# A change to a kernel

A Trainium2 kernel in raw Bass. Each change is traced through the code before it is run; then its result is given, and at the end why.

## The inputs

From the reference program:

~~~python
D_MODEL = 1024
BATCH = 1
SEQ = 256
DEPTH = 2
GRID_W = 64
HEAD_DIM = 64
A_Q_HEADS = 8
A_KV_HEADS = 2
A_GROUP = A_Q_HEADS // A_KV_HEADS
B_HEADS = 4
B_V_DIM = 2 * HEAD_DIM
A_WIDTH = A_Q_HEADS * HEAD_DIM
B_WIDTH = B_HEADS * B_V_DIM
A_Q_COLS = A_Q_HEADS * HEAD_DIM
A_KV_COLS = A_KV_HEADS * HEAD_DIM
B_QK_COLS = 2 * B_HEADS * HEAD_DIM
B_V_COLS = B_HEADS * B_V_DIM
IN_COLS = A_Q_COLS + 2 * A_KV_COLS + 2 * B_QK_COLS + B_V_COLS
N_BRANCH = 2
D_FF = 2816
Q_BLOCK = 128
ROPE_THETA = 10000.0
ROPE_AXIS_DIM = HEAD_DIM // 2
N_ADA = 9
EPS = 1e-6
CTX_LEN = 256
MIX_HALF = D_MODEL // 2
RET_HEADS = 4
RET_DV = MIX_HALF // RET_HEADS
RET_DK = RET_DV // 2
RET_DECAY_BASE = 5
GLA_HEADS = 4
GLA_DV = MIX_HALF // GLA_HEADS
GLA_DK = GLA_DV // 2
GLA_GATE_RANK = 16
GLA_GATE_TAU = 16.0
SCAN_CHUNK = 64
RET_QK = RET_HEADS * RET_DK
RET_V = RET_HEADS * RET_DV
GLA_QK = GLA_HEADS * GLA_DK
GLA_V = GLA_HEADS * GLA_DV
ATT_HEAD_DIM = 64
ATT_Q_HEADS = D_MODEL // ATT_HEAD_DIM
def setup_inputs(seed=0):
    out = dict(first_inputs(seed))
    for name, value in second_inputs(seed + 1).items():
        if name != "x":
            out[name + "_2"] = value
    return out
def setup_inputs(seed=0):
    import zlib
    import numpy as np
    out = dict(_drawn_inputs(seed))
    spreads = {}
    factors = {'ada_b': 4.479,
     'norm_g': 7.278,
     'qk_g': 8.0,
     'lam_p': 8.0,
     'subln_g': 8.0,
     'b_gate': 24.742,
     'final_g': 2.777,
     'ev_gla_gk_b_2': 8.0,
     'ev_gla_norm_g_2': 91.068,
     'od_sink_2': 34.157,
     'ev_ret_theta_2': 6.468}
    for name, (base, spread) in spreads.items():
        noise = np.random.default_rng([zlib.crc32(name.encode()), seed]).standard_normal(out[name].shape)
        drawn = base * np.exp(spread * noise) if base else spread * noise
        out[name] = __import__('jax').numpy.asarray(drawn.astype(out[name].dtype))
    for name, factor in factors.items():
        out[name] = (out[name] * factor).astype(out[name].dtype)
    return out
~~~

## The kernel

This version passes the check below. Parts that the changes do not touch are left out, as marked.

~~~python
from contextlib import ExitStack
import numpy as np
import concourse.bass as bass
from concourse import mybir
F32 = mybir.dt.float32
F32R = mybir.dt.float32r
ALU = mybir.AluOpType
ACT = mybir.ActivationFunctionType
AX_X = mybir.AxisListType.X
P = 128
T = 256
D = 1024
KB = D // P
# ... lines 14 to 24 left out
def shape_constants():
    i = np.arange(P)
    t = np.arange(T)
    ident = np.eye(P)
# ... lines 29 to 71 left out
        self.sem, self.name, self.book, self.count = sem, name, book, 0
# ... lines 73 to 80 left out
    def at(self, key):
        if self.book["known"]:
            return self.book[self.name, key]
        return 1
def program(nc, A, out_ap, book):
    ctx = ExitStack()
    with ctx:
        def sb(name, shape, dt=F32):
            return ctx.enter_context(nc.sbuf_tensor(name, shape, dt))
        def sem(name):
            return ctx.enter_context(nc.semaphore(name))
# ... lines 92 to 100 left out
        hid = sb("hid", [P, 3, 2, T])
        resx = sb("resx", [P, KB, T])
        resc = sb("resc", [P, KB, T])
        nraw = sb("nraw", [P, KB, T])
# ... lines 105 to 107 left out
        pcol = sb("pcol", [P, 512])
        cact = sb("cact", [P, 3, KB])
# ... lines 110 to 112 left out
        R = ctx.enter_context(nc.psum_tensor("R", [P, 4, 512], F32))
# ... lines 114 to 117 left out
        ident, ones = K("ident"), K("ones")
# ... lines 119 to 122 left out
        def part(at, blocks, width=T):
            return arena[:, at * 256:at * 256 + blocks * width].rearrange("p (b t) -> p b t", b=blocks)
        rows, row_at, nrow = [], {}, 0
        def add_rows(name, ap, r):
            nonlocal nrow
            row_at[name] = nrow
            done = 0
            while done < r:
                g, o = (nrow + done) // P, (nrow + done) % P
                k = min(r - done, P - o)
                rows.append((g, o, k, 0, P, ap[done:done + k, :]))
                done += k
            nrow += r
# ... lines 136 to 144 stand in the diff
                r = nrow
                for half in range(2):
                    rows.append((r // P, r % P, 1, 64 * half, 64, A["qk_g"][l, i:i + 1, :]))
                row_at["qk_g", l, i] = r
                nrow += 1
        add_rows("subln_g", A["subln_g"], 2)
        add_rows("b_gate", flat(A["b_gate"], "l d"), 32)
        add_rows("final_g", A["final_g"].rearrange("(r c) -> r c", c=P), 8)
        add_rows("gla_g", A["ev_gla_norm_g_2"], 1)
        add_rows("ada_b", flat(A["ada_b"], "l d"), 144)
        add_rows("b_mod", flat(A["b_mod_2"], "l d"), 96)
        add_rows("ln_g", flat(A["ln_g_2"], "l i d"), 32)
        add_rows("ln_b", flat(A["ln_b_2"], "l i d"), 32)
        groups = (nrow + P - 1) // P
        assert groups * P <= 512
        def pc(name, k=0, n=1):
            a = row_at[name] + k
            return pcol[:, a:a + n]
# ... lines 163 to 173 left out
        stat = ecol[:, 80:160]
        def ada(l, v):
            return (A["ada_w"], l, v, 0, row_at["ada_b"] + 72 * l + 8 * v, ("ada", l, v))
        def wmod(l, v, which):
            return (A["w_mod_2"], l, v, which, row_at["b_mod"] + 48 * l + 8 * v, ("mod", l, v, which))
        MODS = {
# ... lines 180 to 186 left out
            "evx": ([wmod(1, 0, 2), wmod(1, 1, 2)], []),
# ... lines 188 to 190 left out
        for phase in MODS:
            mod_first[phase] = m
            for v in MODS[phase][0] + MODS[phase][1]:
                mod_col[v[5]] = m
                m += 1
        NMOD = m
        def mc(key, k=0, n=1):
            a = mod_col[key] * KB + k
# ... lines 199 to 205 stand in the diff
                  ("odc", 2), ("odx", 6), ("odo", 4), ("M1", 32)]
        first, n = {}, 0
        for name, k in PHASES:
# ... lines 209 to 215 left out
        ff0 = {name: i for i, name in enumerate(("F0", "F1", "F2", "F3", "Mc", "M0", "M1"))}
# ... lines 217 to 219 left out
        mod_step = sem("mod_step")
        mod_turned = sem("mod_turned")
        mod_taken = sem("mod_taken")
# ... lines 223 to 228 stand in the diff
        out_landed = sem("out_landed")
        pe_out = signal("pe_out")
        act_out = signal("act_out")
        dve_out = signal("dve_out")
# ... lines 233 to 237 left out
        hidp = hid[:].rearrange("p s f t -> p (s f) t")
        words = lambda ap: ap.rearrange("p b t -> p (b t)")
        rstd = hid[:, 2, 1, :]
        EVEN = {
# ... lines 242 to 252 left out
            "sp": [words(part(4 + 2 * i, 2)).rearrange("p (c e) -> p c e", c=4) for i in range(2)],
# ... lines 254 to 258 left out
            "vtok": part(24, 4), "p": [part(28 + 4 * i, 2, 512) for i in range(2)],
            "pt": [part(36 + 4 * i, 4) for i in range(2)],
        }
        one_block = lambda at: part(at, 1)[:, 0, :]
# ... lines 263 to 268 stand in the diff
        stats_of = lambda key: STATS.get(key, alone)
        EVEN_ORDER = (0, 1, 2, 3, 4, 5, 6, 7, 10, 11, 8, 9)
        MLP_LN = {"Mc": ("lx0", resx), "M0": ("lc1", resc)}
        EVEN_LN = {"c": ("n6", resx), "x": ("lc0", resc)}
        block = ctx.enter_context(nc.Block())
        @block.sync
        def _(sp):
            sp.wait_ge(dve_out.sem, dve_out.at("rows_clear0"))
            for g, o, k, c0, w, src in rows:
                sp.dma_start(arena[o:o + k, g * P + c0:g * P + c0 + w], src).then_inc(param_landed, 16)
            small = arena[0:1, 1024:1024 + 16 + 8 + 512]
            sp.dma_start(small[:, 0:16], A["od_sink_2"]).then_inc(param_landed, 16)
            sp.dma_start(small[:, 16:24], A["ev_ret_theta_2"].rearrange("a b c -> a (b c)")).then_inc(param_landed, 16)
            sp.dma_start(small[:, 24:536], A["lam_p"].rearrange("a b c -> (a b c)").rearrange("(a c) -> a c", a=1)).then_inc(param_landed, 16)
            def load(n, src, i=0, shape=(8, 256)):
                if n >= RING or not isinstance(i, int):
                    sp.wait_ge(lo_done, START + n - RING + 1 + 6 * i)
                dst = stage[:, n % RING, :].rearrange("p (a b) -> p a b", a=shape[0])
                sp.dma_start(dst, src).then_inc(chunk_landed[n % RING], 16)
# ... lines 288 to 292 left out
            def table_load(which, after):
                sp.wait_ge(*after)
                a = BASE_W + which * TABLE_W
                sp.dma_start(table[:], A["const"][:, a:a + TABLE_W]).then_inc(table_landed.sem, table_landed.dma(which))
            def ffn(name, l, i):
                n = first[name]
                g, u, d = A["ffn_wg"][l, i], A["ffn_wu"][l, i], A["ffn_wd"][l, i]
                load(n, cols(g, 0))
                load(n + 1, cols(u, 0))
                with sp.Fori(0, BODIES) as b:
# ... lines 303 to 307 left out
            def mlp(name, l):
                n = first[name]
                w1, w2 = A["mlp_w1_2"][l], A["mlp_w2_2"][l]
                load(n, cols(w1, 0))
                with sp.Fori(0, BODIES) as b:
# ... lines 313 to 319 left out
            def mixer(l):
                linear(f"in{l}", A["w_in"][l], 9)
                linear(f"gate{l}", A["w_gate"][l], 8)
                n = first[f"out{l}"]
                for c in range(2):
                    load(n + c, cols(A["w_ba"][l], c, 512), 0, (4, 512))
                for c in range(2):
                    load(n + 2 + c, cols(A["w_bb"][l], c, 512), 0, (4, 512))
                for c in range(4):
                    load(n + 4 + c, cols(A["w_o"][l], c))
            def even_small(which):
                sp.wait_ge(dve_out.sem, dve_out.at(("even_free", which)))
                e = EVEN
                key = lrw_landed
# ... lines 334 to 341 stand in the diff
            mixer(1)
            ffn("F3", 1, 1)
            table_load(1, (dve_out.sem, dve_out.at("table_free")))
            ev = A["ev_w_in_2"][0]
# ... lines 346 to 349 left out
            linear("evoc", A["ev_w_out_2"][0], 4)
            even_small("x")
            for c in range(12):
                load(first["evx"] + c, cols(ev, EVEN_ORDER[c]))
            linear("evox", A["ev_w_out_2"][0], 4)
            mlp("Mc", 0)
            mlp("M0", 0)
            linear("odc", A["od_w_qkv_2"][0], 2, 4)
            linear("odx", A["od_w_qkv_2"][0], 6)
            linear("odo", A["od_w_out_2"][0], 4)
            mlp("M1", 1)
            for a in range(2):
                sp.wait_ge(act_out.sem, act_out.at(("out", a)))
                sp.dma_start(out_ap[0, a * P:(a + 1) * P, :], words(part(4 * a, 4))).then_inc(out_landed, 16)
            sp.wait_ge(out_landed, 32)
        @block.gpsimd
        def _(pool):
            def mod_load(m, w, l, v, i=0):
                for q in range(4):
                    c = 4 * m + q
                    if c >= 2:
                        pool.wait_ge(mod_step, 2 * (c - 1) + 8 * i)
                    src = w[l].rearrange("(k p) n -> p k n", p=P)[:, 2 * q:2 * q + 2, bass.ds(v * 1024, 1024)]
                    pool.dma_start(modw[:, c % 2, :].rearrange("p (a b) -> p a b", a=2), src).then_inc(mod_landed[c % 2], 16)
            for phase, (single, loop) in MODS.items():
                m = mod_first[phase]
# ... lines 376 to 382 left out
        def _(pe):
# ... lines 384 to 419 left out
            def down_chunk(n, slot, i, opens, ends=None):
                pe.wait_ge(lo_done, START + n + 1 + 6 * i)
                for d in range(8):
# ... lines 423 to 428 left out
                    if ends in MODS and d == 5:
                        turn_mod(ends, mod_first[ends] + len(MODS[ends][0]) + len(MODS[ends][1]) - 1)
                last.then_inc(chunk_used, 1)
            def ffn(name):
# ... lines 433 to 449 left out
                with pe.Fori(0, BODIES) as b:
                    for j in range(2):
                        up_gate(1 + j, n + 2 + 3 * j, b)
                        up(1 + j, n + 3 + 3 * j, b)
                        if j == 0:
                            turn_mod(name, m, b)
# ... lines 456 to 461 left out
            def mlp(name):
# ... lines 463 to 479 left out
                with pe.Fori(0, BODIES) as b:
                    for j in range(3):
                        up(1 + j, n + 1 + 2 * j, b)
                        if j == 0 and m is not None:
                            turn_mod(name, m, b)
                        down(j, n + 2 + 2 * j, b)
                down(15, n + 31)
            def turn_mod(phase, m, i=0, banks=None):
                banks = R[:, 2:4, :] if banks is None else banks
                pe.wait_ge(mod_step, 8 * (m + 1) + 8 * i)
# ... lines 490 to 496 stand in the diff
                if key == "n6":
                    pe.wait_ge(dve_out.sem, dve_out.at((key, "res", 3)))
                if key in ("lx0", "lc1"):
                    pe.wait_ge(dve_out.sem, dve_out.at((key, "centered", 3)))
                for h in range(4):
                    pe.wait_ge(act_out.sem, act_out.at((key, "sq", h)))
                    for k in range(2 * h, 2 * h + 2):
                        last = mm(out, ones, src[:, k, :], start=k == 0, stop=k == 7, skip_group_check=True)
                last.then_inc(pe_out.sem, pe_out.next((key, "sum")))
            def mean_sums(key, src):
                if key in ("lc0", "lx1"):
                    pe.wait_ge(dve_out.sem, dve_out.at((key, "res", 3)))
                for k in range(8):
                    if k % 2 == 0:
                        pe.wait_ge(dve_out.sem, dve_out.at((key, "res", k // 2)))
                    last = mm(stats_of(key)[3], ones, src[:, k, :], start=k == 0, stop=k == 7, skip_group_check=True)
                last.then_inc(pe_out.sem, pe_out.next((key, "mean")))
            def rms_stat(key):
                column_sums(key)
                if key != "n0":
                    keep_warm(R[:, 1, :], 22)
            def ln_stat(key, res):
                mean_sums(key, res)
                column_sums(key)
                if key != "lx3":
                    keep_warm(R[:, 2, :], 36)
            def transpose(out, src, n=P):
# ... lines 524 to 548 stand in the diff
                n = first[f"in{l}"]
                proj = part(0, 18)
                first_chunk(n, R[:, 0, :], ("in", l))
                qk_banks = ((0, 2, Y[:, 0, :]), (2, 2, Y[:, 1, :]), (4, 1, R[:, 3, 0:T]))
                for c in range(9):
# ... lines 554 to 557 left out
                    if c == 3:
                        for g, (a, w, bank) in enumerate(qk_banks):
                            pe.wait_ge(act_out.sem, act_out.at(("hsq", l, g)))
                            mm(bank, K("blk"), words(part(18, 5)[:, a:a + w, :]), start=True, stop=True) \
                                .then_inc(pe_out.sem, pe_out.next(("hsum", l, g)))
                    if c == 4:
                        turn_mod(f"in{l}", mod_first[f"in{l}"], banks=Y[:, 2:4, :])
                    if c == 5:
                        for g, (a, w, bank) in enumerate(qk_banks):
# ... lines 567 to 569 left out
                    if c == 7:
                        pe.wait_ge(dve_out.sem, dve_out.at(("roped", l, 2)))
                        for e, sel in enumerate(("sel_even", "sel_odd")):
# ... lines 573 to 575 left out
                pe.wait_ge(act_out.sem, act_out.at(("kdup", l)))
# ... lines 577 to 586 left out
                turned = nraw[:].rearrange("p b t -> p (b t)")
                pt_a = turned[:, 0:1024].rearrange("p (h k q) -> p h k q", h=2, k=2)
                pt_d = turned[:, 1024:1536].rearrange("p (k q) -> p k q", k=2)
                prob = lambda s: (part(41, 2), hid[:, 0, :, :]) if s % 2 == 0 else (hid[:, 1, :, :], hid[:, 2, :, :])
                def scores(s):
                    hp, qt = s // 2, s % 2
                    if s >= 2:
                        pe.wait_ge(act_out.sem, act_out.at(("exp", l, s - 2)))
# ... lines 595 to 633 left out
                for s in range(8):
                    scores(s)
                    if s == 0:
                        pe.wait_ge(act_out.sem, act_out.at(("vtok", l)))
# ... lines 638 to 651 left out
                for c in range(4):
# ... lines 653 to 667 left out
                    if c == 0:
                        pe.wait_ge(act_out.sem, act_out.at(("osq", l)))
# ... lines 670 to 676 left out
            def even(which):
                e = EVEN
                proj, vtok = e["proj"], e["vtok"]
                E = EVEN
# ... lines 681 to 687 left out
                for c in range(12):
# ... lines 689 to 705 left out
                    if c == 2:
                        pe.wait_ge(act_out.sem, act_out.at(("lr", which)))
# ... lines 708 to 714 left out
                if which == "x":
                    pe.wait_ge(mod_taken, mod_first["evx"] + 2)
                pe.wait_ge(drained.sem, drained.at(("ev", which, 11)))
                pe.wait_ge(act_out.sem, act_out.at(("la", which)))
# ... lines 719 to 728 left out
                def decays(u):
                    kind, blk, d = u // 4, (u // 2) % 2, u % 2
                    if kind == 1:
                        pe.wait_ge(dve_out.sem, dve_out.at(("la", which)))
                        if u >= 5:
                            pe.wait_ge(act_out.sem, act_out.at(("ee", which, u - 1)))
# ... lines 735 to 757 left out
                def states(u):
                    kind, blk, b = u // 4, (u // 2) % 2, u % 2
                    pe.wait_ge(drained.sem, drained.at(("ke", which, u)))
                    if u == 0:
                        pe.wait_ge(act_out.sem, act_out.at(("vt", which)))
# ... lines 763 to 796 left out
                def norm_sums(p):
                    pe.wait_ge(act_out.sem, act_out.at(("osq", which, p)))
# ... lines 799 to 816 left out
                pe.wait_ge(act_out.sem, act_out.at(("orstd", which, 2)))
# ... lines 818 to 820 left out
            def odd():
                O = ODD
# ... lines 823 to 835 left out
                for kt in range(4):
                    for f in range(2):
                        src = O["v"][:, f, kt * P:(kt + 1) * P]
                        last = transpose(Y[:, kt // 2, (kt % 2) * T + f * P:(kt % 2) * T + (f + 1) * P], src)
                last.then_inc(pe_out.sem, pe_out.next("odvt"))
                for g in range(5):
# ... lines 842 to 844 left out
                    src = [O["q"][:, 2 * g:2 * g + 2, :]] if g < 4 else [O["k"][:, 0, 0:T], O["k"][:, 1, 0:T]]
# ... lines 846 to 852 left out
                pe.wait_ge(act_out.sem, act_out.at("odvt"))
# ... lines 854 to 856 left out
                pe.wait_ge(act_out.sem, act_out.at("odkdup"))
                def scores(h):
                    r = 64 * (h % 2)
                    if h >= 2:
                        pe.wait_ge(act_out.sem, act_out.at(("odexp", h - 2)))
# ... lines 862 to 917 left out
            for k in range(KB):
                if k % 2 == 0:
                    pe.wait_ge(act_out.sem, act_out.at(("final", "n", k // 2)))
# ... lines 921 to 924 left out
        def _(act):
# ... lines 926 to 931 left out
            def done(ins, key):
                ins.then_inc(act_out.sem, act_out.next(key))
# ... lines 934 to 941 left out
            def gate_act(name, func, j, bank, slot, used, i=0, per=2):
# ... lines 943 to 947 left out
                f(hid[:, slot, :, :].rearrange("p f t -> p (f t)"), bank, func).then_inc(act_done, 1)
            def hidden_hi(name, j, slot, i=0, per=2):
# ... lines 950 to 954 left out
                nc.scalar.copy(hhi[:, slot, :, :], hid[:, slot, :, :]).then_inc(hidhi_done, 1)
            def ffn(name):
# ... lines 957 to 959 left out
                gate_act(name, ACT.Silu, 0, R[:, 0, :], 0, n)
                hidden_hi(name, 0, 0)
                with act.Fori(0, BODIES) as b:
                    for j in range(2):
# ... lines 964 to 966 left out
                        gate_act(name, ACT.Silu, 1 + j, R[:, 0, :], s, n + 2 + 3 * j, b)
# ... lines 968 to 990 left out
                        body(b)
                conv(n + 33)
            def squares(key, src, ready):
# ... lines 994 to 1000 stand in the diff
            def inv_root(out, src, n, eps):
                link(f(out, src, ACT.Ln, scale=1.0 / n, bias=eps))
                return f(out, out, ACT.Exp, scale=-0.5)
            def split_hi(key, blocks=KB, at=0, src=None, q=0):
                src = nraw if src is None else src
                for h in range(blocks // 2):
                    act.wait_ge(dve_out.sem, dve_out.at((key, "n", q + h)))
                    done(nc.scalar.copy(xhi[:, at + 2 * h:at + 2 * h + 2, :], src[:, 2 * h:2 * h + 2, :]), (key, "xhi", q + h))
            def root(key, eps):
                act.wait_ge(pe_out.sem, pe_out.at((key, "sum")))
                _, dst, _, _, sums = stats_of(key)
                done(inv_root(dst, sums, D, eps), (key, "rstd"))
            def shifted_hi(target, shift):
                for k in range(KB):
                    if k % 2 == 0:
                        act.wait_ge(dve_out.sem, dve_out.at((target, "n", k // 2)))
                    last = f(xhi[:, k, :], nraw[:, k, :], ACT.Identity, bias=shift(k))
                    if k % 2 == 1:
                        done(last, (target, "xhi", k // 2))
            def rms(key, target, l, i):
                if key != "n0":
                    squares(key, resx, lambda h: (key, "res", h))
                root(key, eps6)
                shifted_hi(target, lambda k: mc(("ada", l, 3 * i), k))
# ... lines 1025 to 1041 stand in the diff
            done(f(stat[0:1, 0:4], stat[0:1, 0:4], ACT.Exp), "lamexp")
            act.wait_ge(dve_out.sem, dve_out.at("small"))
            link(f(ec("theta"), ec("theta"), ACT.Exp))
            done(f(ec("lg_all"), ec("theta"), ACT.Ln, scale=-1.0, bias=one), "lg")
            def mixer(l):
                n = first[f"in{l}"]
                proj = part(0, 18)
                for c in range(9):
# ... lines 1050 to 1053 left out
                    if c == 2:
                        nc.scalar.preload_act_table_set(LN_EXP)
                        act.wait_ge(drained.sem, drained.at(("in", l, 2)))
                        for g, (a, w) in enumerate(((0, 2), (2, 2), (4, 1))):
                            done(f(part(18, 5)[:, a:a + w, :], proj[:, a:a + w, :], ACT.Square), ("hsq", l, g))
                    if c == 3:
                        for g, (a, w, sums) in enumerate(((0, 2, Y[:, 0, :]), (2, 2, Y[:, 1, :]), (4, 1, R[:, 3, 0:T]))):
# ... lines 1061 to 1070 left out
                prob = lambda s: (part(41, 2), hid[:, 0, :, :]) if s % 2 == 0 else (hid[:, 1, :, :], hid[:, 2, :, :])
                turned = nraw[:].rearrange("p b t -> p (b t)")
                pt_a = turned[:, 0:1024].rearrange("p (h k q) -> p (h k) q", h=2, k=2)
                pt_d = turned[:, 1024:1536].rearrange("p (k q) -> p k q", k=2)
                def exps(s):
# ... lines 1076 to 1078 left out
                    for h in range(2):
                        f(pa[:, h, :], R[:, 2 + s % 2, h * T:(h + 1) * T], ACT.Exp, scale=SCALE,
                          bias=stat[:, o + 4 + h:o + 5 + h], accum_out=stat[:, o + 8 + h:o + 9 + h])
                    for h in range(2):
                        last = f(pd[:, h, :], pd[:, h, :], ACT.Exp, scale=SCALE,
                                 bias=stat[:, o + 6 + h:o + 7 + h], accum_out=stat[:, o + 10 + h:o + 11 + h])
# ... lines 1085 to 1135 left out
            def even(which):
                E = EVEN
# ... lines 1138 to 1140 left out
                def exps(u):
# ... lines 1142 to 1144 left out
                    if kind == 0:
                        src = K("pos_f" if d == 0 else "pos_b")
                        plus, minus = ec("lg", 2 * d + blk, 1), ec("neglg", 2 * d + blk, 1)
                    else:
                        act.wait_ge(pe_out.sem, pe_out.at(("bcum", which, u)))
                        src, plus, minus = R[:, 0, 0:T], 1.0 / 16.0, -1.0 / 16.0
# ... lines 1151 to 1212 left out
            def odd():
                O = ODD
# ... lines 1215 to 1269 left out
            rms("n0", "F0", 0, 0)
# ... lines 1271 to 1292 left out
            ln("lx2", resx)
            shifted_hi("M1", lambda k: ec("shift", k, 1))
            mlp("M1")
            ln("lx3", resx)
            for k in range(KB):
                if k % 2 == 0:
                    act.wait_ge(dve_out.sem, dve_out.at(("final", "n", k // 2)))
                last = f(nraw[:, k, :], resx[:, k, :], ACT.Identity, bias=pc("ln_b", 24 + k))
# ... lines 1301 to 1306 left out
        def _(dve):
# ... lines 1308 to 1313 left out
            def done(ins, key):
                ins.then_inc(dve_out.sem, dve_out.next(key))
# ... lines 1316 to 1322 left out
                v.tensor_tensor(wlo[:, s, :], stage[:, s, :], whi[:, s, :].bitcast(F32), ALU.subtract).then_inc(lo_done, 1)
            def mod_step_op(phase, m, which, t, i=0):
                c = 4 * m + t // 2
                if t % 2 == 0:
# ... lines 1327 to 1335 stand in the diff
                    dve.wait_ge(mod_step, 8 * m + t + 8 * i)
                    v.scalar_tensor_tensor(out=acc, in0=w, scalar=cc, in1=acc, op0=ALU.mult, op1=ALU.add).then_inc(mod_step, 1)
            def mod_single(phase, q, lo, hi):
                for t in range(lo, hi):
                    mod_step_op(phase, mod_first[phase] + q, MODS[phase][0][q][3], t)
# ... lines 1341 to 1344 left out
            def take_mod(m, i=0, banks=None):
                banks = R[:, 2:4, :] if banks is None else banks
                dve.wait_ge(mod_turned, m + 1 + i)
                dst = mcol[:, 8 * m:8 * m + 8] if isinstance(i, int) else mcol[:, bass.ds(8 * i + 8 * m, 8)]
                v.tensor_reduce(dst, banks.rearrange("p a (k n) -> p (a k) n", k=4), AX_X, ALU.add).then_inc(mod_taken, 1)
            def mod_bias(phase, a=0, end=None):
                vectors = MODS[phase][0] + MODS[phase][1]
                end = len(vectors) if end is None else end
                dve.wait_ge(mod_taken, mod_first[phase] + end)
                while a < end:
# ... lines 1355 to 1357 left out
                    m, row = mod_first[phase] + a, vectors[a][4]
                    cols = mcol[:, 8 * m:8 * (m + b - a)]
                    last = v.tensor_tensor(cols, cols, pcol[:, row:row + 8 * (b - a)], ALU.add)
                    a = b
                link(last)
            def gated(name, j, bank, slot, i=0, per=2, used=0):
# ... lines 1364 to 1366 left out
                h = hid[:, slot, :, :].rearrange("p f t -> p (f t)")
                v.tensor_tensor(h, h, h if bank is None else bank, ALU.mult).then_inc(gated_done, 1)
            def hidden_lo(name, j, slot, i=0, per=2):
                dve.wait_ge(hidhi_done, pair0[name] + j + 1 + per * i)
                v.tensor_tensor(hlo[:, slot, :, :], hid[:, slot, :, :], hhi[:, slot, :, :].bitcast(F32), ALU.subtract) \
                    .then_inc(hidden_ready, 1)
            def ffn(name):
# ... lines 1374 to 1376 left out
                mod_single(name, 0, 0, 4)
# ... lines 1378 to 1380 left out
                mod_single(name, 0, 4, 8)
                with dve.Fori(0, BODIES) as b:
                    for j in range(2):
# ... lines 1384 to 1389 left out
                        if j == 0:
                            take_mod(m, b)
# ... lines 1392 to 1467 left out
            def split_lo(key, src=None, at=0, blocks=KB, q=0):
                src = nraw if src is None else src
                for h in range(blocks // 2):
                    dve.wait_ge(act_out.sem, act_out.at((key, "xhi", q + h)))
# ... lines 1472 to 1479 left out
            def take_root(key, eps):
                dve.wait_ge(act_out.sem, act_out.at((key, "rstd")))
# ... lines 1482 to 1484 left out
            def final_norm(key):
                take_root(key, 1e-6)
                for k in range(KB):
                    last = v.scalar_tensor_tensor(out=resx[:, k, :], in0=resx[:, k, :], scalar=pc("final_g", k), in1=stats_of(key)[1],
                                                  op0=ALU.mult, op1=ALU.mult)
                link(last)
            def rms(key, target, l, i):
# ... lines 1492 to 1494 left out
                normal_split(key, target, resx, lambda k: mc(("ada", l, 3 * i), k))
            def normal_split(key, target, res, shift):
                rs = stats_of(key)[1]
                def normal(q):
                    for k in (2 * q, 2 * q + 1):
                        last = v.scalar_tensor_tensor(out=nraw[:, k, :], in0=res[:, k, :], scalar=ec("scale", k, 1), in1=rs,
                                                      op0=ALU.mult, op1=ALU.mult)
                    done(last, (target, "n", q))
                def lo(q):
                    dve.wait_ge(act_out.sem, act_out.at((target, "xhi", q)))
                    for k in (2 * q, 2 * q + 1):
                        last = v.scalar_tensor_tensor(out=xlo[:, k, :], in0=nraw[:, k, :], scalar=shift(k),
# ... lines 1507 to 1549 left out
                if split:
                    split_lo(key)
                else:
                    own((key, "n", 3))
# ... lines 1554 to 1566 stand in the diff
            link(v.tensor_tensor(prod, lam[:, :, 0, :], lam[:, :, 1, :], ALU.mult))
            done(v.tensor_reduce(stat[0:1, 0:4], prod, AX_X, ALU.add), "lamdot")
            dve.wait_ge(pe_out.sem, pe_out.at("small"))
            v.tensor_copy(ec("sink"), R[:, 1, 0:16])
            done(v.tensor_copy(ec("theta"), R[:, 1, 16:24]), "small")
            dve.wait_ge(act_out.sem, act_out.at("lamexp"))
            e = stat[0:1, 0:4].rearrange("p (l a) -> p l a", a=2)
            link(v.tensor_tensor(stat[0:1, 4:6], e[:, :, 1], e[:, :, 0], ALU.subtract))
            for l in range(2):
                lam_init = 0.8 - 0.6 * float(np.exp(-0.3 * l))
                last = v.tensor_scalar(stat[0:1, 4 + l:5 + l], stat[0:1, 4 + l:5 + l], -lam_init, None, ALU.add)
# ... lines 1578 to 1581 left out
            dve.wait_ge(act_out.sem, act_out.at("lg"))
            lg = ec("lg_all").rearrange("p (a h) -> p a h", h=2)
            v.tensor_copy(ec("lg")[0:64, :], lg[0:64, :, 0])
            link(v.tensor_copy(ec("lg")[64:128, :], lg[64:128, :, 1]))
# ... lines 1586 to 1591 stand in the diff
            def ada_residual(name, key, l, i):
                link(v.tensor_scalar(ec("g2x"), mc(("ada", l, 3 * i + 2), 0, 8), 0.5, None, ALU.mult))
                ff_residual(name, key, resx, lambda k: ec("g2x", k, 1), 33)
            def mixer(l):
# ... lines 1596 to 1607 left out
                for c in range(9):
                    conv(n + c + 2)
                    if c == 4:
                        take_mod(m, banks=Y[:, 2:4, :])
                        for g, (a, w, _) in enumerate(qk_banks):
                            dve.wait_ge(act_out.sem, act_out.at(("hrstd", l, g)))
                            gain = pcol[:, row_at["qk_g", l, a // 4]:row_at["qk_g", l, a // 4] + 1]
# ... lines 1615 to 1621 left out
                    for _ in range(steps[c]):
                        mod_single(f"in{l}", t // 8, t % 8, t % 8 + 1)
                        t += 1
                prob = lambda s: (part(41, 2), hid[:, 0, :, :]) if s % 2 == 0 else (hid[:, 1, :, :], hid[:, 2, :, :])
                dist = qk_table
                def maxima(s):
# ... lines 1628 to 1632 left out
                    v.tensor_reduce(stat[:, o:o + 2], R[:, 2 + s % 2, :].rearrange("p (h k) -> p h k", h=2), AX_X, ALU.max)
# ... lines 1634 to 1638 left out
                    link(v.tensor_reduce(stat[:, o + 2:o + 4], pd, AX_X, ALU.max))
                    done(v.tensor_scalar(stat[:, o + 4:o + 8], stat[:, o:o + 4], -SCALE, None, ALU.mult), ("max", l, s))
                def normalise(s):
                    pa, pd = prob(s)
                    o = 20 * (s % 2)
                    dve.wait_ge(act_out.sem, act_out.at(("exp", l, s)))
                    link(v.reciprocal(stat[:, o + 12:o + 16], stat[:, o + 8:o + 12]))
                    link(v.tensor_scalar(stat[:, o + 15:o + 16], stat[:, o + 15:o + 16], ec("neglam", l, 1), None, ALU.mult))
                    v.tensor_scalar(pd[:, 0, :], pd[:, 0, :], stat[:, o + 14:o + 15], None, ALU.mult).then_inc(dve_chain, 1)
                    links[0] += 1
                    for h in range(2):
                        v.tensor_scalar(pa[:, h, :], pa[:, h, :], stat[:, o + 12 + h:o + 13 + h], None, ALU.mult)
                    dve.wait_ge(dve_chain, links[0])
                    done(v.scalar_tensor_tensor(out=pd[:, 0, :], in0=pd[:, 1, :], scalar=stat[:, o + 15:o + 16], in1=pd[:, 0, :],
# ... lines 1653 to 1665 left out
                for c in range(4):
                    conv(n + c + 2)
                    if c == 1:
                        dve.wait_ge(act_out.sem, act_out.at(("orstd", l)))
# ... lines 1670 to 1702 left out
            def even(which, res):
                E = EVEN
# ... lines 1705 to 1708 left out
                for c in range(12):
# ... lines 1710 to 1724 left out
                    if c == 4:
                        dve.wait_ge(act_out.sem, act_out.at(("la", which)))
# ... lines 1727 to 1732 left out
                def decays(u):
                    kind, blk, d, b = u // 4, (u // 2) % 2, u % 2, u % 2
                    q, k = proj[:, 12 * kind + blk, :], proj[:, 12 * kind + 2 + blk, :]
                    dve.wait_ge(act_out.sem, act_out.at(("ee", which, u)))
# ... lines 1737 to 1752 left out
                def scan(u):
                    d, b = u % 2, u % 2
                    sp = E["sp"][b]
# ... lines 1756 to 1771 left out
                def y_out(p):
                    kind, blk = p // 2, p % 2
                    dve.wait_ge(act_out.sem, act_out.at(("orstd", which, p)))
# ... lines 1775 to 1806 left out
            def odd():
                O = ODD
# ... lines 1809 to 1838 left out
                def normalise(h):
                    o = 20 * (h % 2)
                    dve.wait_ge(act_out.sem, act_out.at(("odexp", h)))
# ... lines 1842 to 1920 left out
~~~

## The check

Each version is built for the chip and then run in the instruction-level simulator with its race detector on. The run must end, and the outputs must be finite and agree with the reference within bounds. A version can fail by a data race, a semaphore race, a deadlock, NaN or inf, wrong values, a read of memory that it has not written, or a refusal by the build. The simulator fills memory that was never written with NaN and refuses most reads of bytes that still belong to an earlier tile.

## Change 1, to the kernel above

~~~diff
--- before.py
+++ after.py
@@ -136,9 +136,6 @@
         def flat(ap, pattern):
             return ap.rearrange(pattern + " -> (" + pattern.replace("(", "").replace(")", "") + ")") \
                      .rearrange("(r c) -> r c", c=P)
-        add_rows("c", flat(A["c"], "b d"), 8)
-        add_rows("c_2", flat(A["c_2"], "b d"), 8)
-        add_rows("c_ctx_2", A["c_ctx_2"].rearrange("(r c) -> r c", c=P), 8)
         add_rows("norm_g", flat(A["norm_g"], "l i d"), 48)
         for l in range(2):
             for i in range(2):
@@ -199,7 +196,7 @@
             return mcol[:, a:a + n]
         macc_arena = arena[:, 43 * 256:47 * 256]
         macc_even = hid[:].rearrange("p s f t -> p (s f t)")[:, 0:1024]
-        macc_of = lambda phase: macc_even if phase == "evx" else macc_arena
+        macc_of = lambda phase, m: macc_even if phase == "evx" or m == 1 else macc_arena
         PHASES = [("F0", 33), ("in0", 9), ("gate0", 8), ("out0", 8), ("F1", 33),
                   ("F2", 33), ("in1", 9), ("gate1", 8), ("out1", 8), ("F3", 33),
                   ("evc", 12), ("evoc", 4), ("evx", 12), ("evox", 4), ("Mc", 32), ("M0", 32),
@@ -223,6 +220,7 @@
         act_done, gated_done = sem("act_done"), sem("gated_done")
         hidhi_done, hidden_ready = sem("hidhi_done"), sem("hidden_ready")
         param_landed = sem("param_landed")
+        c_landed = sem("c_landed")
         table_landed = signal("table_landed")
         x_landed = sem("x_landed")
         lrw_landed = signal("lrw_landed")
@@ -263,6 +261,7 @@
         beside_even = (part(24, 8), one_block(45), one_block(46), Y[:, 2, 0:T], Y[:, 3, 0:T])
         beside_mlp = (part(0, 8), one_block(8), one_block(9), R[:, 1, 0:T], R[:, 1, T:2 * T])
         STATS = {"n6": beside_even, "lc0": beside_even, "lx0": beside_mlp, "lc1": beside_mlp,
+                 "n0": (part(24, 8), rstd, hid[:, 2, 0, :], None, R[:, 0, 0:T]),
                  "lx2": (nraw[:], one_block(8), one_block(9), R[:, 1, 0:T], R[:, 0, 0:T]),
                  "lx1": (part(24, 8), one_block(32), one_block(33), Y[:, 2, 0:T], Y[:, 3, 0:T])}
         alone = (nraw[:], rstd, hid[:, 2, 0, :], R[:, 1, 0:T], R[:, 0, 0:T])
@@ -334,8 +333,9 @@
                 sp.dma_start(e["lrw"], A["ev_w_in_2"][0].rearrange("(k p) n -> p k n", p=P)[:, :, 3072:3104]).then_inc(key.sem, key.dma((which, 0)))
                 sp.dma_start(e["gkw"], A["ev_gla_gk_w_2"][0].rearrange("a r n -> r a n")).then_inc(key.sem, key.dma((which, 1)))
                 sp.dma_start(e["gkb"], A["ev_gla_gk_b_2"].rearrange("a b n -> a (b n)")).then_inc(key.sem, key.dma((which, 2)))
-            table_load(0, (param_landed, 0))
+            sp.wait_ge(mod_step, 6)
             ffn("F0", 0, 0)
+            table_load(0, (param_landed, 16))
             mixer(0)
             ffn("F1", 0, 1)
             ffn("F2", 1, 0)
@@ -490,7 +490,7 @@
                 if m > 0:
                     pe.wait_ge(mod_taken, m + i)
                 for k in range(KB):
-                    last = nc.tensor.transpose(banks[:, k // 4, (k % 4) * P:(k % 4 + 1) * P], macc_of(phase)[:, k * P:(k + 1) * P], ident)
+                    last = nc.tensor.transpose(banks[:, k // 4, (k % 4) * P:(k % 4 + 1) * P], macc_of(phase, m)[:, k * P:(k + 1) * P], ident)
                 last.then_inc(mod_turned, 1)
             def column_sums(key):
                 src, _, _, _, out = stats_of(key)
@@ -524,25 +524,27 @@
                 return nc.tensor.transpose(out, src, ident[0:n, 0:n])
             nparam = 16 * (len(rows) + 4)
             pe.wait_ge(param_landed, nparam)
-            pe.wait_ge(dve_out.sem, dve_out.at("rows_clear"))
+            pe.wait_ge(dve_out.sem, dve_out.at("rows_clear0"))
             for g in range(groups):
                 last = transpose(R[:, 0, g * P:(g + 1) * P], arena[:, g * P:(g + 1) * P])
             last.then_inc(pe_out.sem, pe_out.next("params"))
-            pe.wait_ge(x_landed, 32)
             for s, (src, res) in enumerate(((arena[:, 2048:4096], resx), (nraw[:].rearrange("p b t -> p (b t)"), resc))):
                 v = src.rearrange("p (a d) -> p a d", a=2)
+                pe.wait_ge(x_landed, 16 * (s + 1))
                 for k in range(KB):
                     for a in range(2):
                         last = transpose(Y[:, k // 2, (k % 2) * T + a * P:(k % 2) * T + (a + 1) * P],
                                          v[:, a, k * P:(k + 1) * P])
                 last.then_inc(pe_out.sem, pe_out.next(("turned", s)))
-                pe.wait_ge(act_out.sem, act_out.at(("turned", s)))
-            rms_stat("n0")
-            turn_mod("start", 0)
+                if s == 0:
+                    pe.wait_ge(act_out.sem, act_out.at(("turned", 0)))
+                    pe.wait_ge(dve_out.sem, dve_out.at("pcol"))
+                    rms_stat("n0")
             small = arena[0:1, 1024:1024 + 536]
             mm(R[:, 1, 0:24], ones[0:1, :], small[:, 0:24], start=True, stop=True).then_inc(pe_out.sem, pe_out.next("small"))
             pe.wait_ge(dve_out.sem, dve_out.at("lam"))
             mm(R[:, 1, 0:2], ones[0:1, :], stat[0:1, 4:6], start=True, stop=True).then_inc(pe_out.sem, pe_out.next("lam"))
+            turn_mod("start", 0)
             turn_mod("start", 1)
             keep_warm(R[:, 1, :], 24)
             def mixer(l):
@@ -994,7 +996,7 @@
                 nc.scalar.preload_act_table_set(LN_EXP)
                 for h in range(4):
                     if key == "n0":
-                        act.wait_ge(act_out.sem, act_out.at(("turned", 1)))
+                        act.wait_ge(act_out.sem, act_out.at(("turned", 0)))
                     else:
                         act.wait_ge(dve_out.sem, dve_out.at(ready(h)))
                     done(f(stats_of(key)[0][:, 2 * h:2 * h + 2, :], src[:, 2 * h:2 * h + 2, :], ACT.Square), (key, "sq", h))
@@ -1025,17 +1027,21 @@
             def ln(key, res):
                 squares(key, res, lambda h: (key, "centered", h))
                 root(key, eps5)
+            for a, src in enumerate((A["c"].rearrange("b (k p) -> p (b k)", p=P), A["c_2"].rearrange("b (k p) -> p (b k)", p=P),
+                                     A["c_ctx_2"].rearrange("(k p) -> p k", p=P))):
+                act.dma_start(cact[:, a, :], src, allow_slow_non_contiguous=True).then_inc(c_landed, 16)
             act.dma_start(base[:], A["const"][:, 0:BASE_W]).then_inc(param_landed, 16)
             act.dma_start(arena[:, 2048:4096].rearrange("p (a d) -> p a d", a=2),
                           A["x"].rearrange("b (a p) d -> p (b a) d", p=P)).then_inc(x_landed, 16)
-            act.dma_start(nraw[:].rearrange("p b t -> p (b t)").rearrange("p (a d) -> p a d", a=2),
-                          A["ctx_2"].rearrange("b (a p) d -> p (b a) d", p=P)).then_inc(x_landed, 16)
-            act.wait_ge(dve_out.sem, dve_out.at("pcol"))
-            done(f(cact[:].rearrange("p a k -> p (a k)"), pcol[:, 0:24], ACT.Silu), "cact")
+            act.wait_ge(c_landed, 48)
+            done(f(cact[:], cact[:], ACT.Silu), "cact")
             for s, res in enumerate((resx, resc)):
                 act.wait_ge(pe_out.sem, pe_out.at(("turned", s)))
                 done(nc.scalar.copy(res[:].rearrange("p b t -> p (b t)").rearrange("p (b t) -> p b t", b=4), Y[:]), ("turned", s))
-            squares("n0", resx, None)
+                if s == 0:
+                    act.dma_start(nraw[:].rearrange("p b t -> p (b t)").rearrange("p (a d) -> p a d", a=2),
+                                  A["ctx_2"].rearrange("b (a p) d -> p (b a) d", p=P)).then_inc(x_landed, 16)
+                    squares("n0", resx, None)
             conv(0)
             conv(1)
             act.wait_ge(dve_out.sem, dve_out.at("lamdot"))
@@ -1327,9 +1333,9 @@
                     dve.wait_ge(mod_landed[c % 2], 16 * (c // 2 + 1) + 32 * i)
                 w = modw[:, c % 2, (t % 2) * 1024:(t % 2) * 1024 + 1024]
                 cc = cact[:, which, t:t + 1]
-                acc = macc_of(phase)
+                acc = macc_of(phase, m)
                 if t == 0:
-                    if m > 0:
+                    if m > 1:
                         dve.wait_ge(mod_turned, m + i)
                     v.tensor_scalar(acc, w, cc, None, ALU.mult).then_inc(mod_step, 1)
                 else:
@@ -1554,13 +1560,10 @@
             for i, count in enumerate((lo_done, gated_done, hidden_ready, act_done)):
                 v.memset(stat[:, 72 + i:73 + i], 0.0).then_inc(count, START)
             done(v.memset(arena[:, (groups - 1) * P:groups * P], 0.0), "rows_clear0")
-            dve.wait_ge(param_landed, 16 * (len(rows) + 4))
-            done(v.memset(stat[:, 79:80], 0.0), "rows_clear")
+            dve.wait_ge(act_out.sem, act_out.at("cact"))
+            mod_single("start", 0, 0, 8)
             dve.wait_ge(pe_out.sem, pe_out.at("params"))
             done(v.tensor_copy(pcol[:], R[:, 0, :]), "pcol")
-            dve.wait_ge(act_out.sem, act_out.at("cact"))
-            mod_single("start", 0, 0, 8)
-            take_mod(0)
             small = arena[0:1, 1024:1024 + 536]
             lam = small[:, 24:536].rearrange("p (x a n) -> p x a n", x=4, a=2)
             prod = arena[0:1, 1600:1600 + 256].rearrange("p (x n) -> p x n", x=4)
@@ -1586,6 +1589,7 @@
             v.tensor_scalar(pc("b_gate", 0, 32), pc("b_gate", 0, 32), 0.5, None, ALU.mult)
             done(v.tensor_scalar(ec("neglg"), ec("lg"), -1.0, None, ALU.mult), "neglg")
             mod_single("start", 1, 0, 8)
+            take_mod(0)
             conv(0)
             take_mod(1)
             mod_bias("start")
~~~

### Trace

1. Hunks in order.
- The rows for `c`, `c_2`, `c_ctx_2` leave `rows`; `nrow`, `pcol` offsets and `len(rows)` shift.
- `macc_of(phase, m)` sends m == 1 to `hid` words 0:1024.
- New semaphore `c_landed`.
- `STATS["n0"]`: squares go to `part(24, 8)`, mean bank None, sums in `R[:, 0, 0:T]`.
- sync: wait `mod_step` 6 before F0; `table_load(0)` after F0 with wait `param_landed` 16.
- PE `turn_mod` passes m.
- PE start: waits `rows_clear0`; `x_landed` waits are 16, then 32; `rms_stat("n0")` sits between the two turns; `turn_mod("start", 0)` comes after lam; the wait for act ("turned", 1) goes.
- Act: squares wait ("turned", 0); three DMAs into `cact`; Silu in place; the ctx DMA follows turned 0.
- DVE: t == 0 waits only for m > 1; `rows_clear` goes; `mod_single("start", 0)` precedes `pcol`; `take_mod(0)` follows `mod_single("start", 1)`.

2. Rows. The total becomes 48+4+2+32+8+1+144+96+32+32 = 399, formerly 423. `groups` is (399+127)//128 = 4 in both cases, so the memset still covers columns 384:512 and groups 0 to 2 are full. The `qk_g` rows fill both 64-column halves. `pc`, `ada` and `wmod` all index through `row_at`, and the only literal offset, `pcol[:, 0:24]`, is removed. `nparam = 16 * (len(rows) + 4)` still counts rows, three small loads and `base`; the c loads use their own semaphore.

3. Is `cact` laid out as before? The old column was 8a+k, with partition p holding element 128k+p. The source `"b (k p) -> p (b k)"` gives step 1 over p and 128 over k, 8 elements, into `cact[:, a, :]` of shape [128, 8]. The order c, c_2, c_ctx_2 is kept. Descriptors are one element each, 1024/16 = 64 per engine plus one, far below 65,535. `act.wait_ge(c_landed, 48)` is the full sum of three DMAs, so no partial count is trusted. `allow_slow_non_contiguous` is a builder option whose definition is not printed.

4. Does Silu read anything else that has not landed? `f` is left out. If its default bias came from `base`, the read would now be early, since the old `pcol` wait is gone. The printed lines pass `bias=` only for eps, one and shifts, so nothing printed shows such a read.

5. PE start. Is the zeroed tail ordered without `rows_clear`? PE waits `param_landed` nparam and `rows_clear0`, whose increment is on the memset itself. DVE reads `small` for lam; its landing is now seen through `dve.wait_ge(pe_out.sem, pe_out.at("params"))`, which follows PE's nparam wait. That chain covers it.

6. `x_landed`. The x DMA is issued at once. The ctx DMA is issued by act after its wait on ("turned", 0), which PE signals only after wait 16. Hence 16 can come from x alone, and 32 means both are full.

7. Y banks. The s=1 transposes overwrite Y; act reads it for turned 0. PE waits `act_out` ("turned", 0) first. After s=1 the removed wait leaves the question of who next writes Y. PE writes R banks 1, 2, 3 until F0; F0's writes to Y follow its first products, which need act's F0 `xhi`, issued after the turned 1 copy on the in-order ScalarE queue, with completion carried by semaphores. No overlap with the copy.

8. Bank R0. `params` is in R0 and DVE copies it to `pcol`. The n0 sums also go to R0. The added `pe.wait_ge(dve_out.sem, dve_out.at("pcol"))` stands before `rms_stat`. Act's later root read of R0 precedes F0's `xhi`, on which the first F0 products depend.

9. `nraw`. Formerly the n0 squares used it; now they use arena 6144:8192, apart from x (2048:4096), small (1024:1560), prod (1600:1856) and macc (11008:12032). Could DVE's `normal` write `nraw` while PE still turns ctx? DVE reaches it after `mod_bias("start")`, which waits `mod_taken` 2, hence `mod_turned` 2, raised by PE transposes issued after the s=1 ones; matmuls complete in order. The write is therefore behind the read.

10. Two macc buffers. m=0 writes the arena; PE turns it at `mod_step` 8. m=1 writes `hid[:, 0:2]` with no wait: nothing earlier touches those words, and `rstd` is `hid[:, 2, 1, :]`. At m=1, t=1 DVE waits `mod_step` 9, its own previous step. PE turns m=1 at 16. At m=2, t=0 DVE waits `mod_turned` 2, so arena reuse is ordered. Act's first write of `hid` slot 0 waits for F0 products issued after the m=1 transposes.

11. Banks 2:4 between turns: turn 1 waits `mod_taken` 1, incremented by `take_mod(0)`. DVE reaches `take_mod(0)` after step 16 and waits `mod_turned` 1; PE raises it after the lam product and `mod_step` 8. No cycle. `keep_warm(R[:, 1, :])` follows turn 1, whose wait for 16 comes after DVE's startup reads of R1 in queue order; the lam copy itself is left out, but the later steps wait on DVE's own counts.

12. Deadlock walk. DVE needs `cact`, which act gives from `c_landed`. Pool chunk 2 waits `mod_step` 2, chunk 3 waits 4, chunk 4 waits 6; steps 1 to 8 run with no PE. Sync passes 6 after all parameter loads are issued. Then pcol, n0 sums, turned 1 and small follow. Act's squares precede its wait for turned 1, so PE is not starved. Act's `conv(0)` needs only sync's first loads; lamdot comes before DVE's `conv(0)`. lamexp, lam, lg, neglg, step 16, take 0, turn 1 and take 1 all proceed.

13. `param_landed` 16 at `table_load`: many DMAs raise it, so a bare 16 would identify none. By then sync has passed F0 loads with n ≥ RING, each waiting `lo_done` above START. DVE's first `conv` follows `pcol`, which follows PE's nparam wait. All increments are ordered before this wait, leaving no choice between them. The table is used in the mixer; no earlier printed line needs it, though the table waits are left out.

14. Weighing. No fault is established. The riskiest new access is DVE's `nraw` write against the later ctx transposes, closed by `mod_bias`'s `dve.wait_ge(mod_taken, ...)` through `mod_turned` 2. Remaining doubt lies in the hidden `f` bias, the hidden table waits and the partial count on `param_landed`. The forecast is that the version will pass.

Verdict before the run: it passes the check (chance of passing: 80 in 100).

### Result

The version passed the check.

## Why change 1 passed

A near version failed with a data race:

~~~text
PsumBankConflict: PSUM bank conflict (core 0): DVE READ(R) and the earlier PE WRITE(R) both use PSUM bank 0, partitions 0-31, and nothing orders them: the earlier instruction is PE instruction #40 and engine DVE is only synchronized with PE instructions through #4.
Prior Instruction I-1131 :  PE Matmult out=[dt.float32@R_set:[[2048, 128], [1, 256]]] in=[dt.float32@nraw_set+768:[[2048, 128], [1, 256]], dt.float32@base_set+128:[[1672, 128], [1, 128]]] start_tensor_calc=False stop_tensor_calc=False tile_size=(128, 128) tile_position=(0, 0) 
[cut]
~~~

From that version to this one (the hunks that bear on the fault; 6 others are left out):

~~~diff
--- before.py
+++ after.py
@@ -535,6 +537,8 @@
                                          v[:, a, k * P:(k + 1) * P])
                 last.then_inc(pe_out.sem, pe_out.next(("turned", s)))
-                pe.wait_ge(act_out.sem, act_out.at(("turned", s)))
-            rms_stat("n0")
+                if s == 0:
+                    pe.wait_ge(act_out.sem, act_out.at(("turned", 0)))
+                    pe.wait_ge(dve_out.sem, dve_out.at("pcol"))
+                    rms_stat("n0")
             small = arena[0:1, 1024:1024 + 536]
             mm(R[:, 1, 0:24], ones[0:1, :], small[:, 0:24], start=True, stop=True).then_inc(pe_out.sem, pe_out.next("small"))
~~~

The weak place is R bank 0. PE turns the parameter rows into `R[:, 0, ...]`, and DVE reads them with `v.tensor_copy(pcol[:], R[:, 0, :])`. PE then writes the n0 sums into `R[:, 0, 0:T]`.

In the kernel before the change, Act waited for "pcol" before the Silu into `cact`. Its ("turned", s) signals came later, and PE waited on them before `rms_stat("n0")`. That chain put the sums behind the DVE read. The change fills `cact` by DMA and removes Act's wait. It also puts `mod_single("start", 0, 0, 8)` before the copy, so the read comes later.

In this version `pe.wait_ge(dve_out.sem, dve_out.at("pcol"))` directly before `rms_stat("n0")` restores the order.

The near version lacks that wait. Its message names a PE matmul with moving operand `nraw_set` (the squares, there still in nraw) into R, against a DVE read of bank 0, with DVE synchronized with PE only through #4. #4 is likely the last of the four parameter transposes.

The rule comes from the message and from the PSUM page: two engines on one bank and quadrant must be ordered. The page adds that the chip does not arbitrate but raises a collision error. This version on a chip: not run.

The trace in hindsight. Step 8 decided it: it quotes the added "pcol" wait and places it before the n0 sums in R bank 0, the pair of the near message. It did not say that Act's removed "pcol" wait had carried this order before. One sentence of step 4 is false: printed lines also pass `bias=` for something other than eps, one and shifts, since the mixer's `exps` passes `bias=stat[:, o + 4 + h:o + 5 + h]` and `bias=stat[:, o + 6 + h:o + 7 + h]`, the scaled maxima. Those calls come after the startup, so the step's conclusion about the Silu stands. Step 14 ranks the `nraw` write as riskiest; the near run shows that bank 0 was the place that broke, though the `nraw` order it gives through `mod_turned` 2 holds. The pass settles, for the simulator, the doubts over left-out lines: the default bias in `f` (step 4), the lam copy (step 11) and the table waits (step 13), as well as the wait for `param_landed` 16.

To carry over. When a change removes a wait on one engine because its operand now comes from elsewhere, list which other engines' PSUM bank reuse that wait ordered through later signals, and find the line that now orders each write behind the old reader.
